# A change to a kernel

A Trainium2 kernel in raw Bass. Each change is traced through the code before it is run; then its result is given, and at the end why.

## The inputs

From the reference program:

~~~python
D_MODEL = 1024
BATCH = 1
SEQ = 256
DEPTH = 1
HG_HEADS = 4
HG_HEAD_K = 128
HG_HEAD_V = 128
HG_KEY = HG_HEADS * HG_HEAD_K
HG_VAL = HG_HEADS * HG_HEAD_V
GLA_HEADS = 4
GLA_HEAD_K = 64
GLA_HEAD_V = 128
GLA_KEY = GLA_HEADS * GLA_HEAD_K
GLA_VAL = GLA_HEADS * GLA_HEAD_V
GLA_GATE_RANK = 16
GLA_GATE_NORMALIZER = 16.0
MIX_WIDTH = HG_VAL + GLA_VAL
IN_SPLITS = (HG_KEY, HG_KEY, HG_VAL, HG_VAL, GLA_KEY, GLA_KEY, GLA_VAL, GLA_GATE_RANK, GLA_VAL)
IN_WIDTH = sum(IN_SPLITS)
CHUNK = 64
PEER_HEADS = 8
PEER_N_KEYS = 128
PEER_N_EXPERTS = PEER_N_KEYS * PEER_N_KEYS
PEER_QUERY_DIM = 256
PEER_HALF = PEER_QUERY_DIM // 2
PEER_TOPK = 16
PEER_BLOCK = 128
EPS = 1e-6
N_BRANCH = 4
BRANCH_W = D_MODEL // 2
DN_HEADS = 4
DN_DK = BRANCH_W // DN_HEADS
DN_DV = BRANCH_W // DN_HEADS
DN_CHUNK = 64
CONV_W = 4
GM_GROUPS = 4
GM_CH = BRANCH_W // GM_GROUPS
GM_CHUNK = 128
SW_HEADS = 8
SW_KV_HEADS = 2
SW_HD = BRANCH_W // SW_HEADS
SW_WINDOW = 128
SW_BLOCK = 128
MEM_LEN = 256
def setup_inputs(seed=0):
    out = dict(first_inputs(seed))
    for name, value in second_inputs(seed + 1).items():
        if name != "x":
            out[name + "_2"] = value
    return out
def setup_inputs(seed=0):
    import zlib
    import numpy as np
    out = dict(_drawn_inputs(seed))
    spreads = {}
    factors = {'hg_lower_logits': 4.292,
     'hg_norm_g': 3.03,
     'gla_norm_g': 2.877,
     'norm_mem_2': 6.334,
     'sinks_2': 120.897,
     'dn_norm_2': 4.532,
     'gm_norm_2': 8.0,
     'spatial_b_2': 5.462,
     'norm2_g': 2.878}
    for name, (base, spread) in spreads.items():
        noise = np.random.default_rng([zlib.crc32(name.encode()), seed]).standard_normal(out[name].shape)
        drawn = base * np.exp(spread * noise) if base else spread * noise
        out[name] = __import__('jax').numpy.asarray(drawn.astype(out[name].dtype))
    for name, factor in factors.items():
        out[name] = (out[name] * factor).astype(out[name].dtype)
    return out
~~~

## The kernel

This version passes the check below. Parts that the changes do not touch are left out, as marked.

~~~python
import concourse.bass as bass
from concourse import mybir
from contextlib import ExitStack
F32 = mybir.dt.float32
F32R = mybir.dt.float32r
U32 = mybir.dt.uint32
I32 = mybir.dt.int32
U8 = mybir.dt.uint8
ALU = mybir.AluOpType
ACT = mybir.ActivationFunctionType
AX = mybir.AxisListType
P = 128
D = 1024
T = 256
NT = T // P
KC = D // P
HALF = KC // 2
EPS = 1e-6
TILE = 512
RING = 3
# ... lines 21 to 27 left out
PH = 8
HP = 2 * PH
NKEY = 128
# ... lines 31 to 86 left out
def build(nc, t, out):
    ctx = ExitStack()
    with ctx:
        def sb(name, shape, dt=F32):
            return ctx.enter_context(nc.sbuf_tensor(name, shape, dt))
        def sem(name):
            return ctx.enter_context(nc.semaphore(name))
# ... lines 94 to 97 left out
        ident = sb("ident", [P, P])
# ... lines 99 to 103 left out
        cols = sb("cols", [P, 94])
# ... lines 105 to 109 left out
        big, ring, actT, past_actT = lease(("big", [P, NKEY * T], F32), ("ring", [P, RING, KC * TILE], F32), ("actT", [P, KC, T], F32), ("past_actT", [P, KC * T], F32))
# ... lines 111 to 115 left out
        ps = ctx.enter_context(nc.psum_tensor("ps", [P, 8, TILE], F32))
        C_N1, C_N2, C_PRE, C_MEM, C_LOG, C_BG, C_CONV, C_SB = 0, 8, 16, 24, 32, 40, 42, 90
# ... lines 118 to 152 left out
        esum = take_small(NT, PH)
        einv = take_small(NT, PH)
# ... lines 155 to 169 left out
        memT = take1(KC, T)
# ... lines 171 to 173 left out
        mixT = take1(KC, T)
        sqtmp = take1(NT, D)
# ... lines 176 to 182 left out
        mk_rest = [mixT[:, c] for c in range(KC)]
        mkv_new = sqtmp
        x0_then_norm_f_loaded = sem("x0_then_norm_f_loaded")
        params_loaded = sem("params_loaded")
        cols_then_mem_loaded = sem("cols_then_mem_loaded")
# ... lines 188 to 198 left out
        scaled_done = sem("scaled_done")
        transposed = sem("transposed")
        actT_done = [sem("actT_by_act"), sem("actT_by_dve")]
        group_done = sem("group_done")
        group_out = sem("group_out")
# ... lines 204 to 210 left out
        masks_then_pool_rows_done = sem("masks_then_pool_rows_done")
        lvl_exponent = sem("lvl_exponent")
        lvl_decay = sem("lvl_decay")
        lvl_scaled = sem("lvl_scaled")
# ... lines 215 to 222 stand in the diff
        wout_done = sem("wout_done")
        h_done = sem("h_done")
        sub_done = sem("sub_done")
        sub_out = sem("sub_out")
        gain_loaded_then_used = sem("gain_loaded_then_used")
# ... lines 228 to 241 left out
        piece_no = {name: k for k, name in enumerate(pieces)}
        loaded_pieces = [name for name in pieces if name[:2] != "up"]
        load_no = {name: k for k, name in enumerate(loaded_pieces)}
# ... lines 245 to 263 left out
        def wq_view(i):
            return ring_half[i % WQ_HOMES].rearrange("p (c n) -> p c n", c=KC)
        def mv_view(c):
            return ring_half[c // HALF].rearrange("p (c n) -> p c n", c=HALF)[:, c % HALF]
        groups1 = ["hq0", "hq1", "hf0", "hf1", "gqk0", "gqk1", "glow", "hi0", "hi1", "gv0", "gv1",
                   "hgate0", "hgate1", "ggate0", "ggate1",
                   "mk0", "wq00", "wq01", "wq10", "wq11", "wq20", "wq21", "wq30", "wq31", "mk1", "mv0", "mv1"]
        group_no = {g: i for i, g in enumerate(groups1)}
        mem_bank = {"mk0": 3, "mk1": 3, "mv0": 3, "mv1": 3}
        def gbank(g):
            if g in mem_bank:
                return mem_bank[g]
            return int(g[3]) if g[:2] == "wq" else group_no[g] % 4
        def query_used(i):
            return group_done, group_no["wq00"] + i + 1
        takeP = arena(big[:], NKEY * T)
        scaled_p = takeP(NT, D)
        qT = takeP(2 * QT_HOMES, T)
        takeP(HP * T - 2 * QT_HOMES * T)
        def query_T(i):
            return qT[:, 2 * (i % QT_HOMES):2 * (i % QT_HOMES) + 2]
        ssb = takeP(NT, HP, NKEY)
# ... lines 286 to 291 left out
        best = takeP(NT, PH, TOP)
# ... lines 293 to 307 left out
        gain_row = cross.rearrange("p h i -> p (h i)")
# ... lines 309 to 336 left out
        wq_loaded = [*query_then_mv_loaded, *tile_loaded]
        def wq_loads(i):
            return 16 * (i // WQ_HOMES + 1 + (loads_p[i - 3] if i in (3, 4) else 0))
# ... lines 340 to 355 left out
        keysT = mixed.rearrange("p n (a m) -> p (n a) m", m=NKEY)
        hn_ps = [ps[:, 6:8, :].rearrange("p b n -> p (b n)"), ps[:, 0:2, :].rearrange("p b n -> p (b n)")]
# ... lines 358 to 544 left out
        def _(sp):
# ... lines 546 to 559 left out
            for k in range(1, NP1):
                load_piece(k)
                if loaded_pieces[k] == "wo01":
                    sp.wait_ge(cum_done, 2 * NF)
                    sp.dma_start(gF, w_mem[:, 0:NF, 0:T]).then_inc(cols_then_mem_loaded, 16)
                    sp.dma_start(index_work.rearrange("p (c a) b -> p c (a b)", c=2), w_mem[:, NF:KC, 0:T]).then_inc(cols_then_mem_loaded, 16)
                if loaded_pieces[k] == "hgate0":
                    sp.dma_start(memtok, t["mem_2"].rearrange("b (n p) d -> p (b n) d", p=P)).then_inc(cols_then_mem_loaded, 16)
            sp.wait_ge(transposed, 8)
            sp.wait_ge(cols_then_mem_loaded, 64)
            sp.dma_start(gain_row, t["norm2_row"].partition_broadcast(P)).then_inc(gain_loaded_then_used, 16)
            sp.dma_start(keysT.rearrange("p a n -> p (a n)"), t["sub_keys_t"]).then_inc(cols_then_mem_loaded, 16)
            sp.wait_ge(piece_lo, NP1)
            for i in range(PH):
                if i == 2:
                    sp.wait_ge(wout_done, 4)
                elif i >= WQ_HOMES:
                    sp.wait_ge(*query_used(i - WQ_HOMES))
                src = t["peer_w_q"][:, i * T:(i + 1) * T].rearrange("(c p) n -> p c n", p=P)
                sp.dma_start(wq_view(i), src).then_inc(wq_loaded[i % WQ_HOMES], 16)
            sp.wait_ge(v_done, batch_of(rows_in["mixT"][0]) + 1)
            sp.wait_ge(cols_then_mem_loaded, 80)
            sp.dma_start(mixT, w_mem[:, :, T:2 * T]).then_inc(cols_then_mem_loaded, 16)
            for k in range(2):
                sp.wait_ge(*query_used(WQ_HOMES + k))
                sp.dma_start(ring_half[k].rearrange("p (c n) -> p c n", c=HALF), w_mem[:, HALF * k:HALF * (k + 1), TILE:2 * TILE]).then_inc(query_then_mv_loaded[k], 16)
            sp.wait_ge(group_out, group_no["mv1"] + 1)
            sp.dma_start(t["mkv_keep"], mkv_new.rearrange("p a n -> p (a n)")).then_inc(hq0a_then_mkv_moved, 16)
            sp.wait_ge(gain_loaded_then_used, 17)
# ... lines 589 to 618 left out
        def _(pool):
# ... lines 620 to 627 left out
            pool.memset(ident[:], 0.0).then_inc(pool_step, 1)
# ... lines 629 to 632 left out
            pool.affine_select(out=ident[:], in_=ident[:], compare_op=ALU.not_equal, fill=1.0, base=0,
# ... lines 634 to 659 left out
            for n in range(NT):
                pool.wait_ge(osum_done, n + 1)
                rsqrt(rstd_o[:, n], mean_o[:, n], sumsq_o[:, n], P, mhalf[:, 0:HEADS1]).then_inc(orstd_done, 1)
            for n in range(NT):
                pool.wait_ge(sumsq_done, 5 + n)
# ... lines 665 to 671 stand in the diff
                pool.wait_ge(hg_then_mean_done, 2 * n + 2)
                pool.tensor_tensor(rstd_x[:, one], mean_x[:, one], mhalf[:, 0:1], ALU.pow).then_inc(rstd_done, 1)
            for k in range(ROWS):
                n, s = k // SLOTS, k % SLOTS
                if k == PICKS * (UNITS - 2):
# ... lines 677 to 681 left out
                if earlier:
                    pool.wait_ge(v_done, batch_of(earlier[-1]) + 1)
                    if name == "mixT" and len(earlier) == 1:
                        pool.wait_ge(group_done, group_no["mk1"] + 1)
# ... lines 686 to 706 left out
        def _(act):
# ... lines 708 to 712 left out
            act.dma_start(cols[:], t["cols"]).then_inc(cols_then_mem_loaded, 16)
# ... lines 714 to 716 left out
            for n, loaded in enumerate((x0_then_norm_f_loaded, x1_then_out_stored)):
                act.wait_ge(loaded, 16)
                act.activation(sqtmp[:, n], resid[:, n], ACT.Square, accum_out=sumsq[:, n:n + 1]).then_inc(sumsq_done, 1)
            def copy_out_T(n_before, dst, gcol=None, first=4):
                for c in (2, 3, 6, 7):
                    act.wait_ge(transposed, n_before + c // 2 + 1)
                    src = ps[:, 4 + c // 2, (c % 2) * T:(c % 2 + 1) * T]
                    if gcol is None:
                        ins = act.activation(dst[:, c], src, ACT.Copy)
                    else:
                        ins = act.activation(dst[:, c], src, ACT.Copy, scale=cols[:, gcol + c:gcol + c + 1])
                    ins.then_inc(actT_done[0], 1)
            def copy_hi_T(n_before, gcol, chunks=range(KC)):
                for c in chunks:
                    act.wait_ge(transposed, n_before + c // 2 + 1)
                    src = ps[:, 4 + c // 2, (c % 2) * T:(c % 2 + 1) * T]
                    act.activation(xh[:, c], src, ACT.Copy, scale=cols[:, gcol + c:gcol + c + 1]).then_inc(actT_done[0], 1)
            def copy_hi_tiles(n_before, *names):
                for n in range(NT):
                    for half in range(2):
                        act.wait_ge(transposed, n_before + 2 * n + half + 1)
                        act.activation(xh[:, 4 * half:4 * half + 4, n * P:(n + 1) * P], ps[:, 4 + 2 * n + half, :].rearrange("p (c t) -> p c t", c=4), ACT.Copy).then_inc(actT_done[0], 1)
# ... lines 739 to 741 left out
            def piece_split_hi(name):
# ... lines 743 to 751 left out
                act.activation(part_of(hi2, name), raw_piece(name), ACT.Copy).then_inc(piece_hi, 1)
# ... lines 753 to 755 left out
            act.activation(hi2[:, 0, 0:D], raw2[:, 0, 0:D], ACT.Copy).then_inc(hq0a_then_dnq0a_hi, 1)
            act.wait_ge(cols_then_mem_loaded, 16)
            copy_hi_T(0, C_N1, range(HALF))
            act.wait_ge(tile_loaded[0], 16)
            act.activation(hi2[:, 0, D:2 * D], raw2[:, 0, D:2 * D], ACT.Copy).then_inc(piece_hi, 1)
            copy_hi_T(0, C_N1, range(HALF, KC))
# ... lines 762 to 764 left out
            def from_group(g):
                act.wait_ge(group_done, group_no[g] + 1)
                return ps[:, gbank(g), :]
            def out_group(g, dst, func, **kw):
                act.activation(dst, from_group(g), func, **kw).then_inc(group_out, 1)
# ... lines 770 to 777 left out
            out_group("gqk0", feat(qF[:, 4:6]), ACT.Copy, scale=GLA_SCALE)
            split_2nd_after("gqk0")
            out_group("gqk1", feat(kF[:, 4:6]), ACT.Copy)
            split_2nd_after("gqk1")
            act.wait_ge(group_done, group_no["glow"] + 1)
            act.activation(glowT[0:RANK], ps[0:RANK, gbank("glow"), 0:T], ACT.Copy).then_inc(group_out, 1)
# ... lines 784 to 787 left out
            for a in range(2):
                act.activation(zg[:, a], ps[:, 7, a * T:(a + 1) * T], ACT.Identity,
                               bias=cols[:, C_BG + a:C_BG + a + 1]).then_inc(act_step, 1)
# ... lines 791 to 793 left out
            link(act.activation(feat(zabs), feat(zabs), ACT.Exp, scale=-1.0))
            act.activation(feat(zabs), feat(zabs), ACT.Ln, bias=1.0).then_inc(softplus_done, 1)
            split_2nd_after("hi0")
            for a in range(NT):
                out_group(f"hi{a}", vtok[:, a, 0:TILE], ACT.Copy)
# ... lines 799 to 804 left out
            for a in range(NT):
                out_group(f"gv{a}", vtok[:, a, TILE:D], ACT.Copy)
            split_2nd_after("gv1")
            for l in range(1, LEVELS):
                level_decay(l)
                if l == 3:
                    act.wait_ge(cols_then_mem_loaded, 32)
                    for n in range(NT):
                        act.activation(sqtmp[:, n], memtok[:, n], ACT.Square, accum_out=sumsq_m[:, n:n + 1]).then_inc(sumsq_done, 1)
                if l == 4:
                    act.wait_ge(rstd_done, 3)
                    act.wait_ge(sumsq_done, 4)
                    for n in range(NT):
                        act.activation(memtok[:, n], memtok[:, n], ACT.Copy, scale=rstd_m[:, n:n + 1]).then_inc(mem_scaled, 1)
# ... lines 819 to 824 left out
            act.activation(dec[:, 1, :, 0:P], dec[:, 1, :, 0:P], ACT.Exp)
            act.activation(dec[:, 1, :, P:T], cum[:, :, P:T], ACT.Exp).then_inc(lvl_decay, 1)
            for c in range(KC):
                act.wait_ge(mem_T, c // 2 + 1)
                act.activation(memT[:, c], ps[:, c // 2, (c % 2) * T:(c % 2 + 1) * T], ACT.Copy, scale=cols[:, C_MEM + c:C_MEM + c + 1]).then_inc(memT_done, 1)
# ... lines 830 to 846 stand in the diff
            def out_memory(g):
                k = ("mk0", "mk1", "mv0", "mv1").index(g)
                out_group(g, mkv_new.rearrange("p a n -> p (a n)")[:, k * TILE:(k + 1) * TILE], ACT.Copy)
            def exponentials(u):
                n, r = unit_of(u)
# ... lines 852 to 855 left out
            def weigh(b):
                rows = rows_of(b)
                n, slots = rows[0] // SLOTS, range(rows[0] % SLOTS, rows[-1] % SLOTS + 1)
                now = slice(slots[0], slots[-1] + 1)
# ... lines 860 to 862 left out
                for s in slots:
                    ins = act.activation(wcol[:, n, s:s + 1], gel[:, n, s:s + 1], ACT.Copy, scale=gsoft[:, n, s:s + 1])
# ... lines 865 to 867 left out
                for s in slots:
                    ins = act.activation(diag[:, s % DIAGS], ident[:], ACT.Copy, scale=wcol[:, n, s:s + 1])
                ins.then_inc(diag_done, 1)
            def squares(n):
                banks = [ps[:, b:b + 2, :].rearrange("p b n -> p (b n)") for b in (2 - 2 * n, 4)]
                unread = (banks[0], probT[:, 512:512 + D] if n else banks[1])
                act.wait_ge(peer_out, 2 * n + 2)
                act.activation(unread[0], resid[:, n], ACT.Square, scale=D ** -0.5, accum_out=meansq_f[:, n:n + 1]).then_inc(sumsq_done, 1)
# ... lines 876 to 883 stand in the diff
                    out_scores(i - 1)
                    if i < PH - 1:
                        weigh(2 * i - 6)
                        weigh(2 * i - 5)
                elif i < 2:
                    out_scores(i)
            out_scores(PH - 1)
            for b in range(2 * PH - 8, BATCHES):
# ... lines 892 to 905 left out
            act.activation(hi2[:, 0, 0:D], raw2[:, 0, 0:D], ACT.Copy).then_inc(hq0a_then_dnq0a_hi, 1)
            act.activation(hi2[:, 0, D:2 * D], raw2[:, 0, D:2 * D], ACT.Copy).then_inc(piece_hi, 1)
# ... lines 908 to 910 left out
            act.activation(ba_hi, ba_w, ACT.Copy).then_inc(ba_split, 1)
# ... lines 912 to 920 left out
            for k, name in enumerate(("dnq", "dnk", "dnv")):
                for a in range(2):
                    f = 4 * k + 2 * a
                    act.activation(convin[:, f:f + 2, CONV - 1:], from2(f"{name}{a}").rearrange("p (f t) -> p f t", f=2), ACT.Copy).then_inc(g2_out, 1)
                    split_2nd_after(f"{name}{a}")
            act.wait_ge(ba_split, 3)
            act.activation(baT, ps[0:2 * DH, 7, 0:T], ACT.Copy).then_inc(ba_split, 1)
# ... lines 928 to 933 left out
            act.activation(flat(sqk), flat(convT[:, 0:2 * DH]), ACT.Square).then_inc(dnsilu_done, 1)
# ... lines 935 to 940 left out
            act.activation(flat(ba), ps[:, g2_bank["ba"], 0:2 * TH], ACT.Copy).then_inc(g2_out, 1)
# ... lines 942 to 945 left out
            link(act.activation(flat(dsp), flat(dsp), ACT.Exp, scale=-1.0))
# ... lines 947 to 960 left out
            for n in range(NT):
                act.activation(prob[:, n * TILE:(n + 1) * TILE], gv2[:, n], ACT.Square, accum_out=sumsq_v[:, n:n + 1]).then_inc(gmv_sq, 1)
            act.wait_ge(row_mm, 2)
            act.activation(flat(brow), ps[:, 6:8, :].rearrange("p b n -> p (b n)"), ACT.Copy).then_inc(brow_done, 1)
# ... lines 965 to 975 left out
            act.activation(flat(qrow), ps[:, 4:6, :].rearrange("p b n -> p (b n)"), ACT.Copy).then_inc(qrow_done, 1)
# ... lines 977 to 979 left out
            act.activation(flat(X), ps[:, 4:6, :].rearrange("p b n -> p (b n)"), ACT.Copy).then_inc(inverse_out, 1)
            for l in range(1, LEVELS):
                for n in range(NT):
                    act.wait_ge(y_mm, NT * (l - 1) + n + 1)
                    width = P // 4 if l < LEVELS - 1 else P // 2
                    act.activation(Y[:, 4 * n:4 * n + 4, 0:width], ps[:, 4 + n, :].rearrange("p (h c) -> p h c", h=DH)[:, :, 0:width], ACT.Copy).then_inc(y_out, 1)
# ... lines 986 to 992 left out
                if l < LEVELS - 1:
                    act.wait_ge(inverse_transposed, l + 1)
                    act.activation(flat(Z), ps[:, 6:8, :].rearrange("p b n -> p (b n)"), ACT.Copy).then_inc(inverse_out, 1)
# ... lines 996 to 998 left out
            act.activation(flat(du), ps[:, 4:6, :].rearrange("p b n -> p (b n)"), ACT.Copy).then_inc(du_done, 1)
            act.activation(flat(wT), ps[:, 6, :], ACT.Copy).then_inc(du_done, 1)
# ... lines 1001 to 1008 left out
            act.activation(flat(S1), ps[:, 7, :], ACT.Copy).then_inc(s1_done, 1)
            out_gates(0, 0)
            split_2nd_after("gate001")
            for n in range(NT):
                act.wait_ge(do_mm, n + 1)
                act.activation(prob[:, n * TILE:(n + 1) * TILE], ps[:, 4 + n, :], ACT.Square).then_inc(dosq_done, 1)
# ... lines 1015 to 1028 left out
            def sw_copy_T(n):
                act.wait_ge(s_tr, n + 1)
                act.activation(sw_rows[n][1], ps[:, (2 if n else 4):6, :].rearrange("p b n -> p (b n)"), ACT.Copy).then_inc(s_trout, 1)
# ... lines 1032 to 1048 left out
            for n in range(NT):
                prT = probT[:, n * 1024:(n + 1) * 1024]
                act.wait_ge(xs_tr, n + 1)
                act.activation(prT, ps[:, 4 + 2 * n:6 + 2 * n, :].rearrange("p b n -> p (b n)"), ACT.Copy).then_inc(xs_trout, 1)
            def y_hi(n):
                act.wait_ge(yT_mm, n + 1)
                b = 4 + 2 * (n % 2)
                act.activation(yh[:, 4 * n:4 * n + 4].rearrange("p c t -> p (c t)"), ps[:, b:b + 2, :].rearrange("p b n -> p (b n)"), ACT.Copy).then_inc(yT_hi, 1)
# ... lines 1057 to 1075 left out
            for h in range(2):
                for n in range(NT):
                    act.wait_ge(fin_mm, 2 * h + n + 1)
                    act.activation(gsb[:, n, h], ps[:, 2 * h + n, :], ACT.Square, scale=D ** -0.5, accum_out=meansq_p[:, h, n:n + 1]).then_inc(sumsq_done, 1)
        @block.vector
        def _(dve):
# ... lines 1082 to 1086 left out
            def mark(ins):
                steps[0] += 1
                ins.then_inc(dve_step, 1)
            def wait_marked():
                dve.wait_ge(dve_step, steps[0])
            for n in range(NT):
                dve.wait_ge(rstd_done, 1 + n)
                dve.tensor_scalar(scaled[:, n], resid[:, n], rstd[:, n:n + 1], None, ALU.mult).then_inc(scaled_done, 1)
            def copy_out_T(n_before, dst, gcol=None, first=4):
                for c in (0, 1, 4, 5):
                    dve.wait_ge(transposed, n_before + c // 2 + 1)
                    src = ps[:, 4 + c // 2, (c % 2) * T:(c % 2 + 1) * T]
                    if gcol is None:
                        ins = dve.tensor_copy(dst[:, c], src)
                    else:
                        ins = dve.tensor_scalar(dst[:, c], src, cols[:, gcol + c:gcol + c + 1], None, ALU.mult)
                    ins.then_inc(actT_done[1], 1)
            def copy_lo_T(rounded_before, gcol, chunks=range(KC)):
                for c in chunks:
                    dve.wait_ge(actT_done[0], rounded_before + 2 * (c // 2) + 2)
                    src = ps[:, 4 + c // 2, (c % 2) * T:(c % 2 + 1) * T]
                    dve.scalar_tensor_tensor(xl[:, c], src, cols[:, gcol + c:gcol + c + 1], xh[:, c].bitcast(F32), ALU.mult, ALU.subtract).then_inc(actT_done[1], 1)
            def copy_lo_tiles(rounded_before, *names):
                for n in range(NT):
                    for half in range(2):
                        dve.wait_ge(actT_done[0], rounded_before + 2 * n + half + 1)
                        cut = (slice(None), slice(4 * half, 4 * half + 4), slice(n * P, (n + 1) * P))
                        dve.tensor_tensor(xl[cut], ps[:, 4 + 2 * n + half, :].rearrange("p (c t) -> p c t", c=4), xh[cut].bitcast(F32), ALU.subtract).then_inc(actT_done[1], 1)
# ... lines 1115 to 1138 left out
            dve.tensor_copy(masks[:, LEVELS], ident[:]).then_inc(masks_then_pool_rows_done, 1)
# ... lines 1140 to 1150 left out
            dve.wait_ge(group_out, group_no["hf1"] + 1)
# ... lines 1152 to 1161 left out
            for f in range(NF):
                for n in range(NT):
                    tok = slice(n * P, n * P + P)
                    dve.tensor_tensor_scan(cum[:, f, tok], ones, gF[:, f, tok], 0.0, ALU.mult, ALU.add).then_inc(cum_done, 1)
# ... lines 1166 to 1204 left out
                    piece_split_lo(next_piece(LEVEL_PIECES1[l - 1], 2))
            dve.wait_ge(params_loaded, 48)
            dve.wait_ge(group_out, group_no["ggate1"] + 1)
            for n in range(NT):
                for a in range(2):
# ... lines 1210 to 1216 stand in the diff
            wait_marked()
            for n in range(NT):
                dve.wait_ge(orstd_done, n + 1)
                for h in range(HEADS1):
                    dve.scalar_tensor_tensor(mixed[:, n, h * P:(h + 1) * P], ps[:, 4 + 2 * n + h // 4, (h % 4) * P:(h % 4 + 1) * P],
# ... lines 1222 to 1225 left out
                half, n = k // 2, k % 2
                dve.wait_ge(wout_done, k + 1)
                part = resid[:, n, half * TILE:(half + 1) * TILE]
                dve.tensor_tensor(part, part, ps[:, 4 * half + n, :], ALU.add).then_inc(h_done, 1)
# ... lines 1230 to 1247 stand in the diff
                for score, rest, top, index in halves:
                    mark(dve.max_index(index[:, 0:8], top[:, 0:8], score))
                    mark(dve.match_replace(rest, top[:, 0:8], score, NEG))
                wait_marked()
# ... lines 1252 to 1256 left out
                for at, a0, a1, nb in ((0, 0, FULL, TOP), (FULL * TOP, FULL, TOP, 4)):
                    mark(dve.tensor_tensor(cand[:, 0:count, at:at + (a1 - a0) * nb].rearrange("p c (a b) -> p c a b", b=nb),
                                           bcast(stop_[:, 0, 0:count, a0:a1], 3, nb), bcast(stop_[:, 1, 0:count, 0:nb], 2, a1 - a0), ALU.add))
                wait_marked()
                top16 = best[:, n, h0:h0 + count]
# ... lines 1262 to 1264 left out
                dve.tensor_scalar(ntop[:, n, h0:h0 + count], top16[:, :, 0], -1.0, None, ALU.mult)
# ... lines 1266 to 1278 left out
                mark(dve.tensor_copy(sidxf[:, :, 0:count], sidx[:, :, 0:count]))
                wait_marked()
                places = pos[:, 0:count].rearrange("p h k -> p (h k)")
                for k, shift in enumerate((0, 2, 4)):
# ... lines 1283 to 1293 left out
                for a in range(2):
                    by_head = pick[:, a, 0:m].rearrange("p (h k) j -> p h k j", k=TOP)
                    mark(dve.tensor_tensor(by_head, by_head, bcast(sidxf[:, a, 0:count], 2, TOP), ALU.mult))
# ... lines 1297 to 1301 left out
                dve.tensor_copy(idx[:, n, TOP * h0:TOP * h0 + m], idxf[:, 0:m]).then_inc(idx_done, 1)
            def search_head(j):
                search(j // PH, j % PH, 1, (j + 1) // 2 if j % 2 else 0)
            def softmax(u):
                n, r = unit_of(u)
                heads = slice(2 * r, 2 * r + 2)
# ... lines 1308 to 1320 left out
            def mean_square(n):
                one = slice(n, n + 1)
# ... lines 1323 to 1326 left out
            def scale_rows(n):
                dve.wait_ge(rstd_done, 6 + n)
                dve.tensor_scalar(scaled2[:, n], scaled2[:, n], rstd_x[:, n:n + 1], None, ALU.mult).then_inc(scaled_done, 1)
            def dot_rows(first, last):
                for k in range(first, last):
                    n, s = k // SLOTS, k % SLOTS
                    row = row_home[home_of[k]][:, 0:D]
                    dve.wait_ge(row_loaded[home_of[k]], row_count(k))
                    ins = dve.tensor_tensor_reduce(out=row, in0=row, in1=hn_ps[n], scale=1.0, scalar=0.0, op0=ALU.mult, op1=ALU.add,
                                                   accum_out=dots[:, n, s:s + 1])
# ... lines 1337 to 1342 stand in the diff
                if j == PH:
                    dve.wait_ge(group_out, group_no["wq31"] + 1)
                    dve.tensor_tensor(hn_ps[1], scaled_p[:, 1], gain_row, ALU.mult).then_inc(gain_loaded_then_used, 1)
                    dve.wait_ge(gain_loaded_then_used, 17)
                if j == NT * PH - 1:
# ... lines 1348 to 1352 left out
                if j + 2 < NT * PH:
                    search_head(j + 2)
                if j == PH + 1:
                    add_peer(0)
                    normed(0)
                if j == PH + 3:
# ... lines 1359 to 1379 left out
            for k, name in enumerate(("dnq", "dnk", "dnv")):
                dve.wait_ge(g2_out, g2_no[name + "1"] + 1)
                for tap in reversed(range(CONV)):
                    for f in range(4 * k, 4 * k + 4):
                        w = cols[:, C_CONV + tap * 12 + f:C_CONV + tap * 12 + f + 1]
                        src = convin[:, f, tap:tap + T]
                        if tap == CONV - 1:
                            mark(dve.tensor_scalar(convT[:, f], src, w, None, ALU.mult))
                        elif tap:
                            mark(dve.scalar_tensor_tensor(convT[:, f], src, w, convT[:, f], ALU.mult, ALU.add))
                        else:
                            ins = dve.scalar_tensor_tensor(convT[:, f], src, w, convT[:, f], ALU.mult, ALU.add)
# ... lines 1392 to 1413 left out
            for a, v in enumerate((dg, brk, rqs)):
# ... lines 1415 to 1453 left out
            dve.tensor_tensor(Z, bcast(ident[:], 1, TH), BT, ALU.subtract).then_inc(z0_done, 1)
# ... lines 1455 to 1581 left out
            for n in range(NBR):
                if n:
                    piece_split_lo(f"up{n}0", f"up{n}1")
                for k, (tau, half) in enumerate(up_order):
# ... lines 1586 to 1616 left out
        def _(pe):
            def keep_busy(bank, count):
                for _ in range(count):
                    pe.matmul(ps[:, bank, 0:P], ident[:], ident[:], start=True, stop=True)
            def transpose_by_tile(src, tile_ready, idle=(0, 0, 0)):
                for n in range(NT):
                    keep_busy(3, idle[n])
                    tile_ready(n)
                    for c in range(KC):
                        ins = pe.transpose(ps[:, 4 + c // 2, (c % 2) * T + n * P:(c % 2) * T + (n + 1) * P], src[:, n, c * P:(c + 1) * P], ident[:])
# ... lines 1627 to 1629 left out
            def transpose_to_tiles(src, tile_ready, idle=(0, 0)):
                for n in range(NT):
                    keep_busy(0, idle[n])
                    tile_ready(n)
                    for c in range(KC):
                        ins = pe.transpose(ps[:, 4 + 2 * n + c // 4, (c % 4) * P:(c % 4 + 1) * P], src[:, n, c * P:(c + 1) * P], ident[:])
                        if c % 4 == 3:
                            ins.then_inc(transposed, 1)
            def bank_free(g):
# ... lines 1639 to 1653 stand in the diff
                if before:
                    pe.wait_ge(g2_out, before[-1] + 1)
                return ps[:, g2_bank[g], :]
            def bank_for(g):
                if g in g2_no:
                    return bank_for2(g)
                bank_free(g)
                return ps[:, gbank(g), :]
            def signal_of(name):
                return group_done if piece_no[name] < NP1 else g2_done
            def need_split(name, chunks=KC):
# ... lines 1665 to 1667 left out
            def three_products(o, cases, fresh=None, chunks=KC):
                for c in range(chunks):
                    if fresh is not None:
                        pe.wait_ge(actT_done[1], fresh + c + 1)
                    for k, (a, b) in enumerate(cases(c)):
                        ins = pe.matmul(o, a, b, start=(c == 0 and k == 0), stop=(c == chunks - 1 and k == 2))
                return ins
            def feature_tile(o, w, f, fresh=None):
                w_hi, w_lo = w
                cut = slice(f * P, (f + 1) * P)
                return three_products(o, lambda c: ((w_hi[:, c, cut], xh[:, c]), (w_hi[:, c, cut], xl[:, c]), (w_lo[:, c, cut], xh[:, c])), fresh)
            def token_tile(o, w, n, cut=slice(0, T)):
                w_hi, w_lo = w
                tok = slice(n * P, (n + 1) * P)
                return three_products(o, lambda c: ((xh[:, c, tok], w_hi[:, c, cut]), (xh[:, c, tok], w_lo[:, c, cut]), (xl[:, c, tok], w_hi[:, c, cut])))
# ... lines 1683 to 1692 left out
            def half_sum(o, name, n):
                w_hi, w_lo = need_split(name, HALF)
                s, tok = int(name[-1]), slice(n * P, (n + 1) * P)
                for c in range(HALF):
                    x_hi, x_lo = xh[:, HALF * s + c, tok], xl[:, HALF * s + c, tok]
                    for k, (a, b) in enumerate(((x_hi, w_hi), (x_hi, w_lo), (x_lo, w_hi))):
# ... lines 1699 to 1714 left out
            transpose_by_tile(scaled, lambda n: pe.wait_ge(scaled_done, n + 1), (20, 0, 15))
# ... lines 1716 to 1718 left out
            ins.then_inc(group_done, 1)
            pe.wait_ge(group_out, group_no["glow"] + 1)
# ... lines 1721 to 1726 left out
            def diagonal_scores(q, k):
                for tau in range(NT):
                    tok = slice(tau * P, tau * P + P)
                    for h in range(HEADS1):
                        f, rows = head_rows(h)
                        ins = pe.matmul(ps[:, 4 + 2 * tau + PLACE[h] // 4, (PLACE[h] % 4) * P:(PLACE[h] % 4 + 1) * P], k[rows, f, tok], q[rows, f, tok], start=True, stop=True)
                    ins.then_inc(lvl_scores, 1)
            def level_scores(n, q, k):
                m = 1 << (n - 1)
                for tau in range(NT):
                    pe.wait_ge(lvl_kept, 2 * tau + 2 if n == 1 else kept_until(n - 1, tau))
                    tok = slice(tau * P, tau * P + P)
                    for h in range(HEADS1):
                        f, rows = head_rows(h)
                        at = (PLACE[h] % 4) * P
                        ins = pe.matmul(ps[:, 4 + 2 * tau + PLACE[h] // 4, at:at + P // 2], k[rows, f, tok], later_half(q[rows, f, tok], m), start=True, stop=True)
                    ins.then_inc(lvl_scores, 1)
            def transpose_memory(chunks):
                for c in chunks:
                    for n in range(NT):
                        ins = pe.transpose(ps[:, c // 2, (c % 2) * T + n * P:(c % 2) * T + (n + 1) * P], memtok[:, n, c * P:(c + 1) * P], ident[:])
# ... lines 1748 to 1753 left out
            for l in range(LEVELS):
                if l < 4:
# ... lines 1756 to 1758 left out
                    token_piece(name, banks, group_done)
                if l == LEVELS - 1:
                    pe.wait_ge(group_out, group_no["ggate1"] + 1)
# ... lines 1762 to 1766 left out
            transpose_memory(range(HALF, KC))
# ... lines 1768 to 1772 left out
            for n in range(NT):
                if n:
                    pe.wait_ge(cross_out, 1)
                for h in range(HEADS1):
                    o = ps[:, 4 + 2 * n + h // 4, (h % 4) * P:(h % 4 + 1) * P]
# ... lines 1778 to 1784 stand in the diff
                        pe.wait_ge(memT_done, KC)
                    if k < 32 and k % 16 == 0:
                        pe.wait_ge(cols_then_mem_loaded, 64 + 2 * k)
                    g, step = (f"mk{k // 16}", k % 16) if k < 32 else (f"mv{(k - 32) // KC}", k % KC)
                    c = step % KC
                    if step == 0:
                        bank_free(g)
                        if g == "mv0":
                            for half in range(2):
                                pe.wait_ge(query_then_mv_loaded[half], 16 * (len(range(half, PH, WQ_HOMES)) + 1))
                    if k < 32:
                        a, w = step // KC, (mk_half, mk_rest)[k // 16]
                        ins = pe.matmul(ps[:, gbank(g), a * T:(a + 1) * T], w[c][:, a * P:(a + 1) * P], memT[:, c], start=(c == 0), stop=(c == KC - 1))
                    else:
                        n = (k - 32) // KC
                        ins = pe.matmul(ps[:, gbank(g), :], memT[:, c, n * P:(n + 1) * P], mv_view(c), start=(c == 0), stop=(c == KC - 1))
                    if k in (15, 31, 39, 47):
                        ins.then_inc(group_done, 1)
            memory(0, 9)
            def mixed_ready(n):
                if n:
                    memory(9, 11)
                pe.wait_ge(mixed_done, (n + 1) * HEADS1)
            transpose_to_tiles(mixed, mixed_ready)
            pe.wait_ge(memT_done, KC)
            for half in range(2):
                for piece in range(2):
                    token_piece(f"wo{half}{piece}", [ps[:, 4 * half + n, :] for n in range(NT)], wout_done,
                                lambda n: pe.wait_ge(actT_done[1], 8 + 2 * n + 2))
# ... lines 1814 to 1836 stand in the diff
                for k in rows_of(b):
                    n, s = k // SLOTS, k % SLOTS
                    for half in range(2):
# ... lines 1840 to 1851 stand in the diff
                    weighted_rows(2 * i - 8)
                    weighted_rows(2 * i - 7)
            key_scores(PH - 1)
            for b in range(2 * PH - 10, BATCHES):
                weighted_rows(b)
                if 8 <= b < 24:
                    memory(2 * b, 2 * b + 2)
            keep_busy(3, 20)
            pe.wait_ge(peer_out, 4)
            transpose_by_tile(scaled2, lambda n: pe.wait_ge(scaled_done, 4 + n + 1), (0, 0, 3))
# ... lines 1862 to 1868 left out
            for n in range(NT):
                ins = pe.transpose(o[:, n * 2 * DH:(n + 1) * 2 * DH], baT[:, n * P:(n + 1) * P], ident[0:2 * DH, 0:2 * DH])
# ... lines 1871 to 1884 left out
            def repeat_row(b, a, m):
                for th in range(TH):
                    if m is ident:
                        ins = pe.transpose(th_out(b, th), rep[:, a, th], ident[:])
# ... lines 1889 to 1895 left out
            repeat_row(6, 1, ident)
# ... lines 1897 to 1905 left out
            repeat_row(4, 2, ident)
            feature_pieces("swq")
            def tokens_by_row(a):
                for th in range(TH):
                    n, h = th // DH, th % DH
                    ins = pe.transpose(th_out(6, th), convT[:, (1 + a) * DH + h, n * P:(n + 1) * P], ident[:])
# ... lines 1912 to 1917 left out
            for n in range(NT):
                ins = token_tile(o[:, T + n * P:T + (n + 1) * P], w, n, slice(P, 2 * P))
# ... lines 1920 to 1922 left out
            for th in range(TH):
                ins = pe.transpose(th_out(4, th), Z[:, th], ident[:])
# ... lines 1925 to 2093 left out
            for n in range(NBR):
# ... lines 2095 to 2097 left out
                for k, (tau, half) in enumerate(up_order):
# ... lines 2099 to 2105 left out
                    tok = slice(tau * P, (tau + 1) * P)
                    three_products(ps[:, 4 + k, :], lambda c: ((yh[:, 4 * n + c, tok], w_hi[:, c]), (yh[:, 4 * n + c, tok], w_lo[:, c]),
                                                               (yl[:, 4 * n + c, tok], w_hi[:, c])), chunks=4).then_inc(up_mm, 1)
            pe.wait_ge(g2_out, len(groups2))
            transpose_to_tiles(merged, lambda n: pe.wait_ge(merged_done, n + 3), (0, 5))
            for half in range(2):
                for s in range(2):
                    for n in range(NT):
                        if half == 0 and s == 0:
                            pe.wait_ge(actT_done[1], 24 + 2 * n + 2)
# ... lines 2116 to 2183 left out
~~~

## The check

Each version is built for the chip and then run in the instruction-level simulator with its race detector on. The run must end, and the outputs must be finite and agree with the reference within bounds. A version can fail by a data race, a semaphore race, a deadlock, NaN or inf, wrong values, a read of memory that it has not written, or a refusal by the build. The simulator fills memory that was never written with NaN and refuses most reads of bytes that still belong to an earlier tile.

## Change 1, to the kernel above

~~~diff
--- before.py
+++ after.py
@@ -215,8 +215,8 @@
         lvl_scores = sem("lvl_scores")
         lvl_kept = sem("lvl_kept")
         cross_out = sem("cross_out")
-        o_done = sem("o_done")
-        osq_done = sem("osq_done")
+        o_then_query_done = sem("o_then_query_done")
+        osq_then_query_out = sem("osq_then_query_out")
         osum_done = sem("osum_done")
         orstd_done = sem("orstd_done")
         mixed_done = sem("mixed_done")
@@ -665,7 +665,7 @@
                 rsqrt(rstd_h[:, n:n + 1], mean_h[:, n:n + 1], sumsq_h[:, n:n + 1], D, mhalf[:, 0:1]).then_inc(rstd_done, 1)
             mv_used = (group_done, group_no["mv1"] + 1)
             home_ready = {"ring3": query_used(3), "ring4": query_used(4), "ring5": (wout_done, 4), "ring2": query_used(PH - 1),
-                          "actT": query_used(PH - 1), "query0": (sub_done, PH), "query1": (group_done, group_no["mk0"] + 1), "keys": (sub_done, PH),
+                          "actT": query_used(PH - 1), "query0": (sub_done, PH + 1), "query1": (group_done, group_no["mk0"] + 1), "keys": (sub_done, PH + 1),
                           "mixT": (mem_T, 4), "memT": mv_used, "ring0": mv_used, "ring1": mv_used, "mkv": (hq0a_then_mkv_moved, 32)}
             def inverse_rms(n):
                 one = slice(n, n + 1)
@@ -830,17 +830,30 @@
             act.wait_ge(lvl_scores, 2 * (LEVELS + 1) + 1)
             act.activation(cross.rearrange("p h i -> p (h i)"), ps[:, 6:8, :].rearrange("p b n -> p (b n)"), ACT.Copy).then_inc(cross_out, 1)
             for n in range(NT):
-                act.wait_ge(o_done, n + 1)
-                act.activation(sqtmp[:, n], ps[:, 4 + 2 * n:6 + 2 * n, :].rearrange("p b n -> p (b n)"), ACT.Square).then_inc(osq_done, 1)
+                act.wait_ge(o_then_query_done, n + 1)
+                act.activation(sqtmp[:, n], ps[:, 4 + 2 * n:6 + 2 * n, :].rearrange("p b n -> p (b n)"), ACT.Square).then_inc(osq_then_query_out, 1)
             copy_hi_tiles(4)
             for name in ("wo00", "wo01"):
                 split_2nd_after(name)
             for n in range(NT):
                 act.wait_ge(h_done, 3 + n)
                 act.activation(vtok[:, n], resid[:, n], ACT.Square, accum_out=sumsq_h[:, n:n + 1]).then_inc(sumsq_done, 1)
-            copy_out_T(8, actT, C_N2)
+            def copy_hn(n):
+                for j, c in enumerate(range(4, KC)):
+                    act.wait_ge(transposed, 8 + 2 * n + c // 4 + 1)
+                    ins = act.activation(actT[:, c, n * P:(n + 1) * P], ps[:, 4 + 2 * n + c // 4, (c % 4) * P:(c % 4 + 1) * P], ACT.Copy,
+                                         scale=cols[:, C_N2 + c:C_N2 + c + 1])
+                    if j % 2:
+                        ins.then_inc(actT_done[0], 1)
+            copy_hn(0)
+            def out_tile_scores(n):
+                act.wait_ge(sub_done, n + 1)
+                act.activation(ssb[:, n, 0:2].rearrange("p a j -> p (a j)"), ps[:, 2, 2 * n * P:2 * (n + 1) * P], ACT.Copy).then_inc(sub_out, 1)
+            def out_tile_query(n):
+                src = ps[:, 0, :].rearrange("p (a t) -> p a t", a=2)
+                return act.activation(query_T(0)[:, :, n * P:(n + 1) * P], src[:, :, n * P:(n + 1) * P], ACT.Copy)
             def out_scores(i):
-                act.wait_ge(sub_done, i + 1)
+                act.wait_ge(sub_done, i + 2)
                 act.activation(ssb[:, :, 2 * i:2 * i + 2].rearrange("p n a j -> p n (a j)"), ps[:, 2, :].rearrange("p (n m) -> p n m", n=NT), ACT.Copy).then_inc(sub_out, 1)
             def out_query(i):
                 out_group(f"wq{i // 2}{i % 2}", feat(query_T(i)), ACT.Copy)
@@ -876,8 +889,16 @@
                 act.wait_ge(hg_then_mean_done, 2 * n + 1)
                 act.activation(unread[1], scaled2[:, n], ACT.Square, scale=D ** -0.5, accum_out=meansq_x[:, n:n + 1]).then_inc(sumsq_done, 1)
             out_memory("mk0")
-            for i in range(PH):
+            act.wait_ge(o_then_query_done, NT + 1)
+            out_tile_query(0).then_inc(osq_then_query_out, 1)
+            copy_hn(1)
+            out_tile_scores(0)
+            act.wait_ge(group_done, group_no["wq00"] + 1)
+            out_tile_query(1).then_inc(group_out, 1)
+            for i in range(1, PH):
                 out_query(i)
+                if i == 1:
+                    out_tile_scores(1)
                 if i == 2:
                     exponentials(0)
                 if i >= 3:
@@ -1210,7 +1231,7 @@
                     g = gate1[:, n, a * TILE:(a + 1) * TILE].rearrange("p (h v) -> p h v", h=4)
                     mark(dve.tensor_tensor(g, g, bcast(gnorm[:, a], 1, 4), ALU.mult))
             for n in range(NT):
-                dve.wait_ge(osq_done, n + 1)
+                dve.wait_ge(osq_then_query_out, n + 1)
                 dve.tensor_reduce(sumsq_o[:, n], sqtmp[:, n].rearrange("p (h v) -> p h v", h=HEADS1), AX.X, ALU.add).then_inc(osum_done, 1)
                 if n == 0:
                     piece_split_lo("wo01")
@@ -1230,18 +1251,18 @@
             for n in range(NT):
                 dve.wait_ge(rstd_done, 4 + n)
                 dve.tensor_scalar(scaled_p[:, n], resid[:, n], rstd_h[:, n:n + 1], None, ALU.mult).then_inc(scaled_done, 1)
-            copy_out_T(8, actT, C_N2)
+                for j, c in enumerate(range(4)):
+                    dve.wait_ge(transposed, 8 + 2 * n + c // 4 + 1)
+                    ins = dve.tensor_scalar(actT[:, c, n * P:(n + 1) * P], ps[:, 4 + 2 * n + c // 4, (c % 4) * P:(c % 4 + 1) * P],
+                                            cols[:, C_N2 + c:C_N2 + c + 1], None, ALU.mult)
+                    if j % 2:
+                        ins.then_inc(actT_done[1], 1)
             iota16 = iota[:, 0:TOP]
-            dve.wait_ge(gain_loaded_then_used, 16)
-            for k in range(2):
-                dve.wait_ge(actT_done[k], 16)
-            dve.wait_ge(scaled_done, 4)
-            mark(dve.tensor_tensor(hn_ps[0], scaled_p[:, 0], gain_row, ALU.mult))
             def search(n, h0, count, signalled):
                 m = count * TOP
                 heads = range(count)
                 halves = [(ssb[:, n, 2 * (h0 + h) + a], srest[:, 2 * h + a], stop_[:, a, h], sidx[:, a, h]) for h in heads for a in range(2)]
-                dve.wait_ge(sub_out, h0 + count)
+                dve.wait_ge(sub_out, h0 + count + (1 if n or h0 else 0))
                 for score, rest, top, index in halves:
                     mark(dve.max(top[:, 0:8], score))
                 wait_marked()
@@ -1337,6 +1358,11 @@
                     if k + 1 in BATCH_ENDS:
                         ins.then_inc(dot_done, 1)
             search_head(0)
+            dve.wait_ge(gain_loaded_then_used, 16)
+            for k in range(2):
+                dve.wait_ge(actT_done[k], 16)
+            dve.wait_ge(scaled_done, 4)
+            mark(dve.tensor_tensor(hn_ps[0], scaled_p[:, 0], gain_row, ALU.mult))
             search_head(1)
             for j in range(NT * PH):
                 first = TOP * j
@@ -1639,15 +1665,16 @@
                 same = [k for k in range(group_no[g]) if gbank(groups1[k]) == gbank(g)]
                 if same:
                     pe.wait_ge(group_out, same[-1] + 1)
+            def query_products(i, tok):
+                o, w = ps[:, i % 2, :].rearrange("p (a t) -> p a t", a=2), wq_view(i)
+                for a in range(2):
+                    for c in range(KC):
+                        ins = pe.matmul(o[:, a, tok], w[:, c, a * P:(a + 1) * P], actT[:, c, tok], start=(c == 0), stop=(c == KC - 1))
+                return ins
             def query_features(i):
                 pe.wait_ge(wq_loaded[i % WQ_HOMES], wq_loads(i))
-                w = wq_view(i)
-                g = f"wq{i // 2}{i % 2}"
-                bank_free(g)
-                for a in range(2):
-                    for c in range(KC):
-                        ins = pe.matmul(ps[:, gbank(g), a * T:(a + 1) * T], w[:, c, a * P:(a + 1) * P], actT[:, c, :], start=(c == 0), stop=(c == KC - 1))
-                ins.then_inc(group_done, 1)
+                bank_free(f"wq{i // 2}{i % 2}")
+                query_products(i, slice(0, T)).then_inc(group_done, 1)
             FRESH = {"hq0": 0, "dnq0": 16}
             def bank_for2(g):
                 before = [k for k in range(g2_no[g]) if g2_bank[groups2[k]] == g2_bank[g]]
@@ -1778,7 +1805,7 @@
                     ins = pe.matmul(o, own[:, n, PLACE[h]], vtok[:, n, h * P:(h + 1) * P], start=True, stop=(n == 0))
                     if n:
                         ins = pe.matmul(o, cross[:, PLACE[h]], vtok[:, 0, h * P:(h + 1) * P], start=False, stop=True)
-                ins.then_inc(o_done, 1)
+                ins.then_inc(o_then_query_done, 1)
             def memory(first, last):
                 for k in range(first, last):
                     if k == 0:
@@ -1814,23 +1841,35 @@
             pe.wait_ge(actT_done[1], 16 - 4)
             memory(11, 14)
             pe.wait_ge(h_done, 4)
-            for n in range(NT):
+            def transpose_hn(n):
                 pe.wait_ge(scaled_done, 2 + n + 1)
                 for c in range(KC):
-                    ins = pe.transpose(ps[:, 4 + c // 2, (c % 2) * T + n * P:(c % 2) * T + (n + 1) * P], scaled_p[:, n, c * P:(c + 1) * P], ident[:])
-                    if n == NT - 1 and c % 2:
+                    ins = pe.transpose(ps[:, 4 + 2 * n + c // 4, (c % 4) * P:(c % 4 + 1) * P], scaled_p[:, n, c * P:(c + 1) * P], ident[:])
+                    if c % 4 == 3:
                         ins.then_inc(transposed, 1)
-                if n == 0:
-                    memory(14, 16)
+            def tile_scores(i, n):
+                for a in range(2):
+                    ins = pe.matmul(ps[:, 2, (2 * n + a) * P:(2 * n + a + 1) * P], query_T(i)[:, a, n * P:(n + 1) * P], keysT[:, 2 * i + a], start=True, stop=True)
+                return ins
+            transpose_hn(0)
+            memory(14, 16)
+            for k in range(2):
+                pe.wait_ge(actT_done[k], 14)
+            pe.wait_ge(wq_loaded[0], wq_loads(0))
+            bank_free("wq00")
+            query_products(0, slice(0, P)).then_inc(o_then_query_done, 1)
+            transpose_hn(1)
+            pe.wait_ge(cols_then_mem_loaded, 80)
+            pe.wait_ge(osq_then_query_out, NT + 1)
+            tile_scores(0, 0).then_inc(sub_done, 1)
             for k in range(2):
                 pe.wait_ge(actT_done[k], 16)
+            query_products(0, slice(P, T)).then_inc(group_done, 1)
             def key_scores(i):
                 pe.wait_ge(group_out, group_no[f"wq{i // 2}{i % 2}"] + 1)
-                if i:
-                    pe.wait_ge(sub_out, i)
+                pe.wait_ge(sub_out, i + 1)
                 for n in range(NT):
-                    for a in range(2):
-                        ins = pe.matmul(ps[:, 2, (2 * n + a) * P:(2 * n + a + 1) * P], query_T(i)[:, a, n * P:(n + 1) * P], keysT[:, 2 * i + a], start=True, stop=True)
+                    ins = tile_scores(i, n)
                 ins.then_inc(sub_done, 1)
             def weighted_rows(b):
                 pe.wait_ge(diag_done, b + 1)
@@ -1840,12 +1879,13 @@
                         ins = pe.matmul(ps[:, 4 + 2 * n + half, :], diag[:, s % DIAGS], row_home[home_of[k]][:, D + half * TILE:D + (half + 1) * TILE],
                                         start=(s == 0), stop=(s == SLOTS - 1))
                 ins.then_inc(v_done, 1)
-            for i in range(PH):
+            for i in range(1, PH):
                 query_features(i)
-                if i == 0:
-                    pe.wait_ge(cols_then_mem_loaded, 80)
-                if i < 2:
-                    key_scores(i)
+                if i == 1:
+                    pe.wait_ge(group_out, group_no["wq00"] + 1)
+                    pe.wait_ge(sub_out, 1)
+                    tile_scores(0, 1).then_inc(sub_done, 1)
+                    key_scores(1)
                 elif i > 2:
                     key_scores(i - 1)
                 if 4 <= i < PH - 1:
~~~

### Trace

**1. Hunks in order.**
- Semaphores `o_done` and `osq_done` are renamed `o_then_query_done` and `osq_then_query_out`.
- `home_ready` for `query0` and `keys` rises from `sub_done` PH to PH+1.
- Act: `copy_hn(n)` copies chunks 4..7 of one token tile to `actT`. `out_tile_scores` (bank 2 to `ssb`) and `out_tile_query` (bank 0 to `query_T(0)`) are new. `out_scores` waits i+2.
- Act main loop: head 0 is peeled and the loop starts at 1.
- DVE: renamed wait. Chunks 0..3 are copied per tile. The `hn_ps[0]` product and its waits move behind `search_head(0)`. The `sub_out` target in `search` changes.
- PE: `query_products`; third increment of `o_then_query_done`; `transpose_hn` into banks 4,5 or 6,7; `tile_scores`; head 0 peeled; `key_scores` waits `sub_out` i+1.

**2. Counts of `transposed` and `actT_done`.** `transpose_hn` increments at c=3 and c=7, so n=0 gives 9, 10 and n=1 gives 11, 12. The total of four is unchanged. DVE waits `8 + 2*n + c//4 + 1` with c in 0..3: 9, then 11. Act with c in 4..7 waits 10, then 12. Each matches the bank it reads: DVE 4+2n, Act 5+2n.
`actT_done` stands at 12 on both sides (8 from the first norm, 4 from the mixed tiles). Two increments per tile (j=1, 3) give 14 and 16, the values PE waits for. The j=0 copy carries no increment, but the Trainium skill's TensorE page calls Act and DVE strict FIFO queues, and the j=1 copy follows it there, as with `weigh`'s single increment on its last `ins`.

**3. Do the transposes overwrite something still read in banks 4..7?** `pe.wait_ge(h_done, 4)` comes first, so the wout sums in banks 4,5 have been consumed. Banks 6,7 held mixed tile 1; `pe.wait_ge(actT_done[1], 16 - 4)` stands above, and the low copies themselves wait for the high copies. Tile 1 goes to banks 6,7 while Act and DVE read 4,5, and each bank has one reader. There is no collision.

**4. First half of query 0.** PE waits both `actT_done` at 14, so `actT[:, :, 0:128]` is complete; the later copies write columns 128..255. It waits `wq_loaded[0]` at 16, and `bank_free("wq00")`: index 16, bank 0, earlier users 0, 4, 8, 12, so `group_out` 13. Wout's use of bank 0 ended with `h_done`.
`o` has shape [P,2,256]; tile 0 writes columns 0..127 and 256..383. Could the a=1 `start` damage a=0? The Trainium skill's PSUM page says the flag clears bits and not data over the bank, and a=0's eight products have already finished, so its sum stays. The second half repeats that at 128..255 and 384..511, leaving the first half's data alone.

**5. Act reads bank 0 while PE returns to it?** Act `out_tile_query(0)` waits `o_then_query_done` 3 (two from the o loop, then this one) and brings `osq_then_query_out` to 3. PE waits `osq_then_query_out, NT + 1` = 3 before `tile_scores(0, 0)`, hence before `query_products(0, slice(P, T))`. The read is over. DVE's waits on this semaphore are 1 and 2, both met by Act's earlier squares in order. Each renamed semaphore has one incrementing engine.
The second half increments `group_done` as wq00, after mk0's increment in `memory(14, 16)`. Act's `out_tile_query(1)` waits 17 and increments `group_out` after `out_memory("mk0")`, so the order of groups holds. `query_features(2)` reuses bank 0 after `group_out` 17.

**6. `sub_done` and `sub_out`.** PE: `tile_scores(0,0)` makes `sub_done` 1, `tile_scores(0,1)` 2, `key_scores(1)` 3, `key_scores(4)` 6, `key_scores(7)` 9 = PH+1. Act: tile 0 waits 1, tile 1 waits 2, `out_scores(i)` waits i+2. `sub_out` follows: 1, 2, then i+2. `key_scores(i)` waits i+1, which is head i-1 evacuated: for i=1 that is 2, both tiles; for i=7 it is 8. Before `tile_scores(0,1)` PE waits `sub_out` 1, so Act has left bank 2.
`search`: (n=0, h0=0) waits 1, tile 0 only, which suffices. (0,1) waits 3; (1,0) waits 2; (1,7) waits 9. All match. `home_ready` at 9 is the last score product. Any further use in left-out lines cannot be judged.

**7. Shapes.** `ssb[:, n, 0:2]` flattens to 256; its source is columns 256n..256n+255 of bank 2, where `tile_scores` put (2n+a)*128. `query_T(0)[:, :, n*P:...]` is [P,2,128] and so is the sliced source. Act reads PSUM and writes SBUF, which is legal.

**8. Deadlock across the peeled head.** PE: `transpose_hn(0)` needs `scaled_done` 3, DVE's first scaling, which precedes its wait for `transposed` 9. DVE then scales tile 1 (`rstd_done` 5, from Act's squares issued before `copy_hn(0)`) and waits for 11. PE needs 14 on both sides: Act `copy_hn(0)` and DVE tile 0 have what they need. Act does `out_memory("mk0")` (PE finished k=15), then the tile query, then `copy_hn(1)` on `transposed` 12, which PE issues without waiting for Act's query. Act then waits `sub_done` 1, for which PE needs only keys at `cols_then_mem_loaded` 80 and `osq_then_query_out` 3. PE's wait for 16 is met by Act's already passed `copy_hn(1)`.
Next, PE runs `query_features(1)` in bank 1, waits `group_out` 17 and `sub_out` 1, and issues tile 1's scores. Act: `out_query(1)`, `out_tile_scores(1)`, then `out_scores(1)` in the `elif i < 2` branch. PE's `key_scores(1)` needs `group_out` 18 and `sub_out` 2, both issued before Act blocks on `sub_done` 3. No cycle appears.
At i=2 Act's `exponentials(0)` needs DVE heads 0 and 1; DVE's `search_head(1)` needs `sub_out` 3, already given. Between them DVE waits gain 16, whose load SP issues after `transposed` 8, before any wq load.

**9. The keys and wq loads.** The keys load is the fifth 16 on its semaphore, and the mixT load is held behind 80, so 80 cannot be met by another transfer. SP refills home 0 for i=5 after `query_used(0)`, `group_done` 17, which is the second half of query 0; the first half precedes it on PE.

**10. Early `search_head(0)`.** The removed waits guarded `hn_ps[0]`, banks 6,7; they moved with it, so Act's reads of bank 7 have ended before DVE writes. Could search scratch overlap `index_work`, which the mk0 weights occupy? The layout is left out, but `sub_out` 1 follows PE's `tile_scores(0,0)`, which comes after `memory(14, 16)` in PE order, so those reads are over either way. The `mark` of the product is covered by later `wait_marked` calls in `search_head(1)`, before the rows are dotted.

**11. `query_T` reuse.** If QT_HOMES is 2, `out_query(2)` overwrites head 0's query. Act has passed `sub_done` 2 in `out_tile_scores(1)`, so both tiles were scored. Head 3 over head 1 follows `out_scores(1)`; head 4 over head 2 follows `out_scores(2)` at i=3.

**12. Weighing.** No fault was met. The riskiest access is PE's second write to bank 0 while Act empties its first half, closed by `pe.wait_ge(osq_then_query_out, NT + 1)`. The renumbered `sub_done`/`sub_out` counts agree at every printed use. The remaining doubt lies in left-out lines that may use those semaphores. The forecast is that the version passes.

Verdict before the run: it passes the check (chance of passing: 92 in 100).

### Result

The version passed the check. It also gave the right result on a Trainium2 chip.

## Why change 1 passed

A near version failed with a data race:

~~~text
PsumBankConflict: PSUM bank conflict (core 0): Activation READ(ps) and the earlier DVE READ(ps) both use PSUM bank 4, partitions 0-31, and nothing orders them: the earlier instruction is DVE instruction #138 and engine Activation is only synchronized with DVE instructions through #136.
[cut]
~~~

From that version to this one:

~~~diff
--- before.py
+++ after.py
@@ -840,5 +840,5 @@
                 act.activation(vtok[:, n], resid[:, n], ACT.Square, accum_out=sumsq_h[:, n:n + 1]).then_inc(sumsq_done, 1)
             def copy_hn(n):
-                for j, c in enumerate((2, 3, 6, 7)):
+                for j, c in enumerate(range(4, KC)):
                     act.wait_ge(transposed, 8 + 2 * n + c // 4 + 1)
                     ins = act.activation(actT[:, c, n * P:(n + 1) * P], ps[:, 4 + 2 * n + c // 4, (c % 4) * P:(c % 4 + 1) * P], ACT.Copy,
@@ -1252,5 +1252,5 @@
                 dve.wait_ge(rstd_done, 4 + n)
                 dve.tensor_scalar(scaled_p[:, n], resid[:, n], rstd_h[:, n:n + 1], None, ALU.mult).then_inc(scaled_done, 1)
-                for j, c in enumerate((0, 1, 4, 5)):
+                for j, c in enumerate(range(4)):
                     dve.wait_ge(transposed, 8 + 2 * n + c // 4 + 1)
                     ins = dve.tensor_scalar(actT[:, c, n * P:(n + 1) * P], ps[:, 4 + 2 * n + c // 4, (c % 4) * P:(c % 4 + 1) * P],
~~~

The most easily broken place is the split of the tile copies between Act and DVE. `transpose_hn` no longer places two chunks over all tokens in a bank: it writes `ps[:, 4 + 2 * n + c // 4, ...]`, four chunks of one tile per bank. Tile 0 has chunks 0..3 in bank 4 and 4..7 in bank 5; tile 1 uses 6 and 7. Both engines wait only on `transposed`, so nothing orders them against each other.

`for j, c in enumerate(range(4, KC))` on Act and `range(4)` on DVE give each bank one reader: DVE reads 4 and 6, Act 5 and 7.

The near version kept `(2, 3, 6, 7)` and `(0, 1, 4, 5)`. Under the new placement chunks 0, 1 (DVE) and 2, 3 (Act) share bank 4, and the message reports two reads of bank 4 by those engines with nothing ordering them; likely these tile 0 copies. In the kernel before the change those chunk lists were safe because `4 + c // 2` put DVE's in banks 4 and 6 and Act's in 5 and 7.

The rule comes from the PSUM skill page, and the message agrees: two engines must not access one bank and quadrant at once, reads against reads included, even at different columns.

The trace in hindsight. The forecast was right. Step 2 decided it by computing "DVE 4+2n, Act 5+2n" as the banks read, and step 3 closed it with "each bank has one reader", which is the property the near version lacked. Step 12 nevertheless named PE's second write to bank 0 as the riskiest access. Step 11 rested on an assumed `QT_HOMES` of 2, step 9 on an inferred `WQ_HOMES` of 5, and step 6 left uses in unprinted lines open; the pass shows no fault there that the check detects.

To carry over. When a change moves chunks to other PSUM banks, recompute which engine reads each bank from the new index formula; a chunk split that kept Act and DVE in separate banks before may put two unordered reads in one bank.
